# A change to a kernel

A Trainium2 kernel in Tile. Each change is traced through the code before it is run; then its result is given, and at the end why.

## The inputs

From the reference program:

~~~python
D_MODEL = 1024
BATCH = 1
SEQ = 512
DEPTH = 2
HGRN_WIDTH = D_MODEL // 2
HGRN_HEAD_DIM = 128
HGRN_HEADS = HGRN_WIDTH // HGRN_HEAD_DIM
HGRN_CHUNK = 64
HGRN_PROJ = 4 * HGRN_WIDTH
RWKV_WIDTH = D_MODEL // 2
RWKV_HEAD_DIM = 64
RWKV_HEADS = RWKV_WIDTH // RWKV_HEAD_DIM
RWKV_DECAY_LORA = 64
RWKV_AAA_LORA = 64
RWKV_GATE_LORA = 128
RWKV_LN_EPS = 64e-5
RWKV_PROJ = 3 * RWKV_WIDTH + RWKV_DECAY_LORA + RWKV_AAA_LORA + RWKV_GATE_LORA
AR_PROJ = HGRN_PROJ + RWKV_PROJ
ATTN_HEADS = 8
ATTN_HEAD_DIM = D_MODEL // ATTN_HEADS
MOBA_BLOCK = 256
MOBA_TOPK = 3
MOBA_QCHUNK = 64
ROPE_THETA = 10000.0
D_FF = 4 * D_MODEL
PLE_DIM = 256
N_EVEN = (DEPTH + 1) // 2
N_ODD = DEPTH // 2
NORM_EPS = 1e-6
kernel_name = 'hybrid_hgrn2_rwkv7_moba_trunk'
_drawn_inputs = setup_inputs
def setup_inputs(seed: int = 0) -> dict:
    key = jax.random.key(seed)
    ks = iter(jax.random.split(key, 40))
    def normal(shape, scale):
        return jax.random.normal(next(ks), shape, jnp.float32) * scale
    def gain(shape):
        return 1.0 + normal(shape, 0.05)
    D = D_MODEL
    mix_w = HGRN_WIDTH + RWKV_WIDTH
    return {
        'x': normal((BATCH, SEQ, D), 1.0),
        'p': normal((DEPTH, BATCH, SEQ, PLE_DIM), 1.0),
        'attn_norm': gain((DEPTH, D)),
        'mlp_norm': gain((DEPTH, D)),
        'w_in_ar': normal((N_EVEN, D, AR_PROJ), D ** -0.5),
        'w_out_ar': normal((N_EVEN, mix_w, D), mix_w ** -0.5),
        'hgrn_lb': normal((DEPTH + 1, HGRN_WIDTH), 0.5),
        'hgrn_onorm': gain((N_EVEN, HGRN_WIDTH)),
        'rwkv_mu': jax.random.uniform(next(ks), (N_EVEN, RWKV_PROJ), jnp.float32),
        'rwkv_w0': jax.random.uniform(next(ks), (N_EVEN, RWKV_WIDTH), jnp.float32, -3.0, 1.0),
        'rwkv_w2': normal((N_EVEN, RWKV_DECAY_LORA, RWKV_WIDTH), 0.1 * RWKV_DECAY_LORA ** -0.5),
        'rwkv_a0': normal((N_EVEN, RWKV_WIDTH), 0.5),
        'rwkv_a2': normal((N_EVEN, RWKV_AAA_LORA, RWKV_WIDTH), 0.1 * RWKV_AAA_LORA ** -0.5),
        'rwkv_g2': normal((N_EVEN, RWKV_GATE_LORA, RWKV_WIDTH), RWKV_GATE_LORA ** -0.5),
        'rwkv_kk': 0.85 + normal((N_EVEN, RWKV_WIDTH), 0.05),
        'rwkv_ka': 1.0 + normal((N_EVEN, RWKV_WIDTH), 0.05),
        'rwkv_rk': normal((N_EVEN, RWKV_WIDTH), 0.1),
        'rwkv_ln_w': gain((N_EVEN, RWKV_WIDTH)),
        'rwkv_ln_b': normal((N_EVEN, RWKV_WIDTH), 0.02),
        'w_qkv': normal((N_ODD, D, 3 * D), D ** -0.5),
        'w_o_attn': normal((N_ODD, D, D), D ** -0.5),
        'q_norm': gain((N_ODD, ATTN_HEAD_DIM)),
        'k_norm': gain((N_ODD, ATTN_HEAD_DIM)),
        'w_up': normal((DEPTH, D, D_FF), D ** -0.5),
        'w_down': normal((DEPTH, D_FF, D), D_FF ** -0.5),
        'ple_proj': normal((DEPTH, PLE_DIM, D), PLE_DIM ** -0.5),
        'ple_norm': gain((DEPTH, D)),
        'ple_gate': normal((DEPTH, D, D), D ** -0.5),
    }
def setup_inputs(seed=0):
    import zlib
    import numpy as np
    out = dict(_drawn_inputs(seed))
    spreads = {}
    factors = {'hgrn_lb': 3.842,
     'hgrn_onorm': 2.952,
     'rwkv_w2': 8.0,
     'rwkv_a2': 4.176,
     'rwkv_kk': 8.0,
     'rwkv_ka': 3.068,
     'rwkv_ln_w': 3.198,
     'rwkv_ln_b': 7.805,
     'q_norm': 8.0,
     'k_norm': 8.0,
     'ple_norm': 2.725}
    for name, (base, spread) in spreads.items():
        noise = np.random.default_rng([zlib.crc32(name.encode()), seed]).standard_normal(out[name].shape)
        drawn = base * np.exp(spread * noise) if base else spread * noise
        out[name] = jnp.asarray(drawn.astype(out[name].dtype))
    for name, factor in factors.items():
        out[name] = (out[name] * factor).astype(out[name].dtype)
    return out
~~~

## The kernel

This version passes the check below. Parts that the changes do not touch are left out, as marked.

~~~python
import math
from contextlib import ExitStack
import numpy as np
import concourse.bass as bass
import concourse.tile as tile
from concourse import mybir
from concourse._compat import with_exitstack
F32 = mybir.dt.float32
F32R = mybir.dt.float32r
F16 = mybir.dt.float16
BF16 = mybir.dt.bfloat16
I32 = mybir.dt.int32
U8 = mybir.dt.uint8
AF = mybir.ActivationFunctionType
OP = mybir.AluOpType
# ... lines 16 to 23 stand in the diff
NJ = S // P
KAPPA = math.exp(-0.5)
EPS = 1e-6
# ... lines 27 to 29 left out
VEC = {}
# ... lines 31 to 45 left out
def host_constants():
    c = np.zeros((P, NCST), np.float32)
    def put(name, a):
        o, n = CST[name]
        c[:, o:o + n] = a.reshape(P, n)
    i = np.arange(P)
    s, t = i[:, None], i[None, :]
    same = (s // 64) == (t // 64)
# ... lines 54 to 74 left out
W_ORDER = ([("in", c) for c in range(N_IN)] + [("ple0", c) for c in range(2)] + [("out", c) for c in range(8)]
           + [("mlp0", c) for c in range(64)] + [("gate0", c) for c in range(8)]
# ... lines 77 to 82 stand in the diff
    seq = [("u", 0)]
    for g in range(1, NG):
        seq += [("u", g), ("d", g - 1)]
    return seq + [("d", NG - 1)]
def host_weights(inp):
    def tiles(w):
        k, n = w.shape
        c = WU * P // k
        return w.reshape(k // P, P, n // c, c).transpose(2, 1, 0, 3).reshape(n // c, P, WU)
    out = np.empty((NW, P, WU), np.float32)
    def put(name, blocks):
# ... lines 94 to 104 stand in the diff
        order += [hp, 8 + hp, 16 + hp]
    put("qkv", [qkv[c] for c in order])
    put("o", tiles(inp["w_o_attn"][0]))
# ... lines 108 to 117 left out
def host_vectors(inp):
    v = np.zeros((P, NVEC), np.float32)
    def put(name, a):
        o, n = VEC[name]
        v[:, o:o + n] = a.reshape(n, P).T
# ... lines 123 to 136 left out
    lora[:, 2] = inp["rwkv_g2"][0]
    return v, lora
@with_exitstack
def trunk(ctx, tc, wts, xT, pT, vecs, lora, cst, rope, out, upto="all", dbg=None, mode=None):
# ... lines 141 to 155 stand in the diff
        o, _ = VEC[name]
        return (vec if t is None else t)[:, o + i:o + i + 1]
# ... lines 158 to 160 left out
    ident = cc("ident")
    vech = const.tile([P, NVEC], F32, name="vech")
    V.tensor_scalar(vech, vec, 0.5, None, op0=OP.mult)
    ones = const.tile([P, 1], F32, name="ones")
    V.memset(ones, 1.0)
    id16 = const.tile([P, P], F16, name="id16")
    V.tensor_copy(id16, ident)
# ... lines 168 to 199 stand in the diff
        a = small.tile([P, n], F32, name=f"ra_{tag}")
        V.tensor_scalar(a.bitcast(I32), m.bitcast(I32), 1, None, op0=OP.logical_shift_right)
        V.tensor_scalar(y.bitcast(I32), a.bitcast(I32), -1.0, MAGIC, op0=OP.mult, op1=OP.add)
        for _ in range(3):
            V.tensor_mul(a, y, y)
            V.scalar_tensor_tensor(a, a, -0.5, m, op0=OP.mult, op1=OP.mult)
# ... lines 206 to 213 stand in the diff
        else:
            A.activation(h, src, AF.Copy, scale=scale)
            V.scalar_tensor_tensor(l, src, scale, h.bitcast(F32), op0=OP.mult, op1=OP.subtract)
        return h, l
    class Stats:
        def __init__(self, n, cols=1, width=512):
            self.n, self.cols, self.i = n, cols, 0
            self.ps = pst.tile([P, 512], F32, name="pst")
        def add(self, sq, rhs):
            for j in range(NJ):
                T.matmul(self.ps[:, j * self.cols:(j + 1) * self.cols], sq[:, j * P:(j + 1) * P], rhs,
                         start=(self.i == 0 and j == 0), stop=(self.i == self.n - 1),
                         skip_group_check=True)
            self.i += 1
        def rs(self, scale, eps, tag, floor=None):
            c = NJ * self.cols
            m = small.tile([P, c], F32, name=f"m_{tag}")
            if floor is None:
                V.tensor_scalar(m, self.ps[:, :c], scale, eps, op0=OP.mult, op1=OP.add)
# ... lines 233 to 238 stand in the diff
            full = nrm.tile([P, S], F32, name="bc")
            V.tensor_copy(full.rearrange("p (c w) -> p c w", w=P // cols),
                          rt[:, :, None].to_broadcast([P, NJ * cols, P // cols]))
        for j in range(NJ):
            lhs = full[:, j * P:(j + 1) * P] if cols > 1 else rt[:, j:j + 1].to_broadcast([P, P])
# ... lines 244 to 255 stand in the diff
        def E(name="e", bufs=EB, shape=None, dt=F32):
            return ex.tile(shape or [P, S], dt, name=name, bufs=bufs)
        def Hh():
# ... lines 259 to 268 stand in the diff
            nc.scalar.dma_start(t, cst[:, CST[nm][0]:CST[nm][0] + S])
            t16 = mp.tile([P, S], BF16, name=nm)
            G.tensor_copy(t16, t)
            sm.append(t16)
# ... lines 273 to 292 left out
        c1 = mp.tile([P, 4], F32, name="c1")
        V.tensor_scalar(c1, lb, 0.5, 0.5, op0=OP.mult, op1=OP.add)
        c2 = mp.tile([P, 4], F32, name="c2")
# ... lines 296 to 314 stand in the diff
        lwa = mp.tile([P, S], F32, name="lwa")
        sg = mp.tile([P, S], F32, name="sg")
        def lora_evac(i, ps):
            r = mixed(12 + i, ps, "e")
            if i == 0:
                A.activation(lwa[:64], r[:64], AF.Tanh)
                V.tensor_copy(lwa[64:], r[64:])
            else:
                th = E()
                A.activation(th, r, AF.Tanh, scale=0.5)
                G.tensor_scalar(sg, th, 0.5, 0.5, op0=OP.mult, op1=OP.add)
        AZ = mp.tile([P, 2, 2, 2, P], F32, name="AZ")
        BZ = mp.tile([P, 2, 2, 2, P], F32, name="BZ")
# ... lines 328 to 331 left out
        hs = [slice(0, 64), slice(64, 128)]
        def c8(t):
            return t.rearrange("p (c t) -> p c t", t=64)
# ... lines 335 to 341 stand in the diff
        o_b = {}
# ... lines 343 to 349 stand in the diff
            G.tensor_scalar(th, th, 0.5, 0.5, op0=OP.mult, op1=OP.add)
            c = E()
            V.tensor_tensor_scan(c, s64, th, 0.0, op0=OP.mult, op1=OP.add)
            pd = E("pd", 1, [P, 8, 65])
            G.memset(pd[:, :, 0:1], 1.0)
# ... lines 355 to 361 stand in the diff
            kk = E()
            A.activation(kk, k, AF.Copy, scale=vcol("kk", hp))
            sq = E()
            A.activation(sq, kk, AF.Square)
# ... lines 366 to 379 stand in the diff
            G.tensor_scalar(ta, ta, -0.5, -0.5, op0=OP.mult, op1=OP.add)
            G.tensor_mul(ta, ta, kk)
            bh = ta
            V.tensor_mul(bh, bh, pi)
            al = E()
# ... lines 385 to 420 stand in the diff
                V.copy_predicated(XT, m8[:, 0, None, :].to_broadcast([P, 4, P]), n16)
                A.copy(X, four(lambda i: XT[:, i, :], lambda i: id16))
                for l in range(1, 6):
                    pp = E("pp", 1, [P, 4, P], F16)
                    A.copy(pp, four(lambda i: n16[:, i, :], lambda i: X[:, i, :]))
                    ps1 = four(lambda i: XT[:, i, :], lambda i: pp[:, i, :])
# ... lines 427 to 451 stand in the diff
                MU = E("MU", 1, [P, 2, 2, P])
                A.copy(MU.rearrange("p a x (h f) -> p a h x f", h=2),
# ... lines 454 to 460 stand in the diff
                        T.matmul(o, BZ[:, a, 0, c_, :], MU[:, a, 1, :], start=True, stop=False)
                        T.matmul(o, BZ[:, a, 1, c_, :], TOK[a][:, 1, :], start=False, stop=True)
                    pv = ps.rearrange("p (x c f) -> p x c f", x=2, c=2)
                    for h in range(2):
                        V.tensor_tensor(GB[hs[h], 2 * a:2 * a + 2, hs[h]], pv[hs[h], 0, :, hs[h]],
                                        cc("istack")[hs[h], None, :].to_broadcast([64, 2, 64]), op=OP.add)
                        for c_ in range(2):
# ... lines 468 to 484 stand in the diff
                    if c_ == 0:
# ... lines 486 to 497 stand in the diff
                    T.matmul(ps[:, c_ * 64:c_ * 64 + 64], SB[:, ch, :], rh_[:, ch * 64:ch * 64 + 64], start=True, stop=True)
# ... lines 499 to 505 stand in the diff
            sq = E()
            A.activation(sq, yc, AF.Square)
# ... lines 508 to 540 stand in the diff
            V.tensor_scalar(ff, ff, TINY, None, op0=OP.max)
            A.activation(ff, ff, AF.Ln)
# ... lines 543 to 556 stand in the diff
                d = Hh()
                G.tensor_tensor(w(d), w(b), w(b)[:, :, H - 1:H].to_broadcast([P, n, 2 * H]), op=OP.subtract)
                A.activation(w(d)[:, :, H:], w(d)[:, :, H:], AF.Exp)
# ... lines 560 to 566 stand in the diff
                V.copy_predicated(at, m8[:, l, None, :].to_broadcast([P, NJ, P]), j4(ps))
            d = Hh()
            G.tensor_tensor(j4(d), j4(b), j4(b)[:, :, P - 1:P].to_broadcast([P, NJ, P]), op=OP.subtract)
            A.activation(d, d, AF.Exp, scale=-1.0)
            G.tensor_mul(d, d, k)
            A.activation(b, b, AF.Exp)
# ... lines 573 to 584 stand in the diff
            V.tensor_copy(st_[:, :P], ps[:, :P])
# ... lines 586 to 689 stand in the diff
        def up(g):
            nonlocal pos
            for c in range(4):
                def evac(m, ps):
                    r = tmp.tile([P, S], F32, name="r")
                    V.scalar_tensor_tensor(r, ps, 0.0, rb, op0=OP.max, op1=OP.mult)
                    A.activation(r, r, AF.Square)
                    hs[g, c] = split(hid, r, "hid")
                gemm(wnext(f"mlp{l}", pos), xg, evac)
                pos += 1
        def down(g):
            nonlocal pos
            for c in range(4):
                def evac(m, ps):
# ... lines 704 to 710 stand in the diff
            (up if kind == "u" else down)(g)
# ... lines 712 to 718 stand in the diff
                A.activation(t, ps, AF.Tanh, scale=0.5)
# ... lines 720 to 726 stand in the diff
        return st, xg
    def attention(st, xg):
        ph = ExitStack()
        ap = ph.enter_context(tc.tile_pool(name="ap", bufs=1))
        ax = ph.enter_context(tc.tile_pool(name="ax", bufs=2))
        rt, rb = norm_finish(st, "n")
# ... lines 733 to 735 left out
        for nm in ("qn", "kn"):
            tab[nm] = ap.tile([P, 2, S], F32, name=f"t{nm}")
# ... lines 738 to 742 left out
        res = {}
# ... lines 744 to 752 left out
        def qk_evac(ps, nm):
            u = ax.tile([P, S], F32, name="u", bufs=3)
            V.tensor_mul(u, ps, rb)
            sq = ax.tile([P, S], F32, name="sq", bufs=1)
            A.activation(sq, u, AF.Square)
            s2 = Stats(1)
            s2.add(sq, ones)
            r = s2.rs(1.0 / P, EPS, nm)
            if nm == "qn":
# ... lines 762 to 775 stand in the diff
                V.reduce_max(mx, ps[:, :n], axis=AX.X)
                V.tensor_scalar(mx, mx, sc[:, i:i + 1], -1.0, op0=OP.mult, op1=OP.mult)
                pt = ax.tile([P, n], F32, name=f"pt{i}")
# ... lines 779 to 781 left out
                G.tensor_scalar(pt, pt, sm, None, op0=OP.mult)
                pts.append(pt)
# ... lines 784 to 799 stand in the diff
                t["q"], t["sc"] = qk_evac(ps, "qn")
            def evk(m, ps):
                t["k"] = qk_evac(ps, "kn")
# ... lines 803 to 809 stand in the diff
                A.copy(t["v"], pt.rearrange("p (j t) -> p j t", t=P))
            for n, ev in enumerate((evq, evk, evv)):
                gemm(wnext("qkv", 3 * h + n), xg, ev)
# ... lines 813 to 827 stand in the diff
    c, rope = host_constants()
    v, lora = host_vectors(inp)
# ... lines 830 to 835 left out
def kernel(**inputs):
# ... lines 837 to 840 left out
    for name, a in host_arrays(inputs).items():
        arrays[f"in_{name}_dram"] = a
        args.append(nc.dram_tensor(f"in_{name}_dram", a.shape, mybir.dt.from_np(a.dtype), kind="ExternalInput").ap())
    args.append(nc.dram_tensor("out_0_dram", OUT_SHAPE, F32, kind="ExternalOutput").ap())
# ... lines 845 to 849 left out
~~~

## The check

Each version is built for the chip and then run in the instruction-level simulator with its race detector on. The run must end, and the outputs must be finite and agree with the reference within bounds. A version can fail by a data race, a semaphore race, a deadlock, NaN or inf, wrong values, a read of memory that it has not written, or a refusal by the build. The simulator fills memory that was never written with NaN and refuses most reads of bytes that still belong to an earlier tile. Tile gives a tile its slot at its first write; tiles of one tag take their slots in the order in which the code first writes them, while other ready work may be reordered; a deadlock over slots is found when the kernel is built.

## Change 1, to the kernel above

~~~diff
--- before.py
+++ after.py
@@ -16,8 +16,9 @@
 AX = mybir.AxisListType
 PSUM = bass.MemoryType.PSUM
 WU = 1024
-EB = 8
-HB = 6
+EB = 9
+HB = 8
+OFS = 3000
 P = 128
 S = 512
 D = 1024
@@ -77,6 +78,8 @@
            + [("qkv", c) for c in range(N_QKV)] + [("ple1", c) for c in range(2)] + [("o", c) for c in range(8)]
            + [("mlp1", c) for c in range(64)] + [("gate1", c) for c in range(8)])
 NW = len(W_ORDER)
+WI = {(nm, h): 4 * g + h for g, nm in enumerate("qfigrkv") for h in range(4)}
+WI["l", 0], WI["l", 1] = 28, 29
 W_INDEX = {n: i for i, n in enumerate(W_ORDER)}
 NG = 8
 def mlp_order():
@@ -94,11 +97,10 @@
         for c, b in enumerate(blocks):
             out[W_INDEX[(name, c)]] = b
     win = tiles(inp["w_in_ar"][0])
-    order = [28, 29]
-    for h in range(4):
-        order += [16 + h, 20 + h, 24 + h, 4 + h, h, 8 + h, 12 + h]
-    put("in", [win[c] for c in order])
-    put("out", tiles(inp["w_out_ar"][0]))
+    put("in", win)
+    qkv = tiles(inp["w_qkv"][0])
+    wo = inp["w_out_ar"][0].reshape(2, 4, P, D)
+    put("out", [b for h in range(4) for b in tiles(wo[:, h].reshape(2 * P, D))])
     qkv = tiles(inp["w_qkv"][0])
     order = []
     for hp in range(8):
@@ -141,15 +143,18 @@
     nc = tc.nc
     V, A, G, T = nc.vector, nc.scalar, nc.gpsimd, nc.tensor
     const = ctx.enter_context(tc.tile_pool(name="const", bufs=1))
-    wraw = ctx.enter_context(tc.tile_pool(name="wraw", bufs=2))
-    wsp = ctx.enter_context(tc.tile_pool(name="wsp", bufs=3))
     small = ctx.enter_context(tc.tile_pool(name="small", bufs=4))
     nrm = ctx.enter_context(tc.tile_pool(name="nrm", bufs=1))
-    pj = ctx.enter_context(tc.tile_pool(name="pj", bufs=3, space=PSUM))
+    pj = ctx.enter_context(tc.tile_pool(name="pj", bufs=2, space=PSUM))
     pst = ctx.enter_context(tc.tile_pool(name="pst", bufs=1, space=PSUM))
-    pm = ctx.enter_context(tc.tile_pool(name="pm", bufs=4, space=PSUM))
+    pmh = ctx.enter_context(tc.tile_pool(name="pmh", bufs=2, space=PSUM))
+    pmr = ctx.enter_context(tc.tile_pool(name="pmr", bufs=3, space=PSUM))
+    xp = ctx.enter_context(tc.tile_pool(name="xp", bufs=1))
+    x = [xp.tile([P, S], F32, name=f"x{k}") for k in range(8)]
     vec = const.tile([P, NVEC], F32, name="vec")
     nc.scalar.dma_start(vec, vecs)
+    for k in range(8):
+        (nc.sync if k % 2 else nc.scalar).dma_start(x[k], xT[:, k, :])
     cs = const.tile([P, NKEEP], F32, name="cs")
     nc.scalar.dma_start(cs, cst[:, :NKEEP])
     def vcol(name, i=0, t=None):
@@ -168,32 +173,35 @@
     def dump(name, t):
         if dbg is not None and name in dbg:
             nc.sync.dma_start(dbg[name], t)
-    wpos = [0]
+    W = {}
     def wnext(name, c):
         i = W_INDEX[(name, c)]
-        assert i == wpos[0], (name, c, i, wpos)
-        wpos[0] += 1
-        raw = wraw.tile([P, WU], F32, name="wr")
-        nc.sync.dma_start(raw, wts[i])
-        hi = wsp.tile([P, WU], F32R, name="whi")
-        lo = wsp.tile([P, WU], F32R, name="wlo")
-        A.copy(hi, raw)
-        V.tensor_sub(lo, raw, hi.bitcast(F32))
-        return hi, lo
+        parts = []
+        n = W["parts"]
+        u = WU // n
+        for z in range(n):
+            raw = W["raw"].tile([P, u], F32, name="wr")
+            nc.sync.dma_start(raw, wts[i, :, z * u:z * u + u])
+            hi = W["split"].tile([P, u], F32R, name="whi")
+            lo = W["split"].tile([P, u], F32R, name="wlo")
+            A.copy(hi, raw)
+            V.tensor_sub(lo, raw, hi.bitcast(F32))
+            parts.append((hi, lo))
+        return parts
     def mm3(ps, wh, wl, xh, xl, first, last):
         T.matmul(ps, wh, xh, start=first, stop=False)
         T.matmul(ps, wh, xl, start=False, stop=False)
         T.matmul(ps, wl, xh, start=False, stop=last)
-    def gemm(w, acts, evac, nk=8, korder=None):
-        hi, lo = w
+    def gemm(w, acts, evac, nk=8):
         width = WU // nk
         ntile = width // P
-        korder = korder or list(range(nk))
+        per = nk // len(w)
         for m in range(ntile):
             ps = pj.tile([P, S], F32, name="pj")
-            for n, k in enumerate(korder):
-                sl = slice(k * width + m * P, k * width + m * P + P)
-                mm3(ps, hi[:, sl], lo[:, sl], acts[k][0], acts[k][1], n == 0, n == nk - 1)
+            for k in range(nk):
+                hi, lo = w[k // per]
+                o = (k % per) * width + m * P
+                mm3(ps, hi[:, o:o + P], lo[:, o:o + P], acts[k][0], acts[k][1], k == 0, k == nk - 1)
             evac(m, ps)
     def rsqrt(m, n, tag):
         y = small.tile([P, n], F32, name=f"rs_{tag}")
@@ -206,8 +214,9 @@
             V.scalar_tensor_tensor(y, a, 1.5, y, op0=OP.add, op1=OP.mult)
         return y
     def split(pool, src, tag, scale=None):
-        h = pool.tile([P, S], F32R, name=f"{tag}")
-        l = pool.tile([P, S], F32R, name=f"{tag}")
+        kw = {"bufs": 4} if tag == "os" else {}
+        h = pool.tile([P, S], F32R, name=tag, **kw)
+        l = pool.tile([P, S], F32R, name=tag, **kw)
         if scale is None:
             A.copy(h, src)
             V.tensor_sub(l, src, h.bitcast(F32))
@@ -233,6 +242,23 @@
             else:
                 V.tensor_scalar(m, self.ps[:, :c], floor, None, op0=OP.max)
             return rsqrt(m, c, tag)
+    class NormAcc:
+        def __init__(self, ring):
+            self.ring, self.t = ring, None
+        def add(self, src, eng="act"):
+            sq = nrm.tile([P, S], F32, name="acc") if self.t is None else self.ring()
+            if eng == "act":
+                A.activation(sq, src, AF.Square)
+            else:
+                V.tensor_mul(sq, src, src)
+            if self.t is None:
+                self.t = sq
+            else:
+                G.tensor_add(self.t, self.t, sq)
+        def rs(self, tag):
+            st = Stats(1)
+            st.add(self.t, ones)
+            return st.rs(1.0 / D, EPS, tag)
     def bcast_rows(rt, cols, pool, tag):
         ps = pool.tile([P, S], F32, name=tag)
         if cols > 1:
@@ -244,12 +270,12 @@
             T.matmul(ps[:, j * P:(j + 1) * P], lhs, ident, start=True, stop=True)
         return ps
     def norm_finish(st, tag):
-        rt = st.rs(1.0 / D, EPS, tag)
+        rt = st.rs(tag)
         ps = bcast_rows(rt, 1, pj, "pj")
         rb = nrm.tile([P, S], F32, name="rb")
         A.copy(rb, ps)
         return rt, rb
-    def layer0_mixer(actp, op):
+    def layer0_mixer(actp):
         ph = ExitStack()
         mp = ph.enter_context(tc.tile_pool(name="mp", bufs=1))
         ex = ph.enter_context(tc.tile_pool(name="ex", bufs=2))
@@ -259,10 +285,12 @@
             return ex.tile([P, S], F32, name="h", bufs=HB)
         m8 = mp.tile([P, 13, P], U8, name="m8")
         lo_, n_ = CST["lev"]
-        for i in range(13):
-            t = E("hw", 2, [P, P])
-            nc.scalar.dma_start(t, cst[:, lo_ + i * P:lo_ + i * P + P])
-            G.tensor_copy(m8[:, i, :], t)
+        m8f = m8.rearrange("p l t -> p (l t)")
+        for i in range(0, 13 * P, S):
+            n = min(S, 13 * P - i)
+            t = E()
+            nc.scalar.dma_start(t[:, :n], cst[:, lo_ + i:lo_ + i + n])
+            G.tensor_copy(m8f[:, i:i + n], t[:, :n])
         sm = []
         for nm in ("s64", "s128"):
             t = E()
@@ -296,19 +324,15 @@
         V.tensor_scalar(c2, lb, -0.5, 0.5, op0=OP.mult, op1=OP.add)
         marks = cc("ar").rearrange("p (x t) -> p x t", x=2)
         xs = []
-        st = Stats(8)
+        st = NormAcc(E)
         for k in range(8):
-            xt = E()
-            nc.sync.dma_start(xt, xT[:, k, :])
-            xs.append(split(actp, xt, "act", vcol("an0", k)))
-            sq = Hh()
-            A.activation(sq, xt, AF.Square)
-            st.add(sq, ones)
+            xs.append(split(actp, x[k], "act", vcol("an0", k)))
+            st.add(x[k], "act" if k % 2 else "dve")
         rt, rb = norm_finish(st, "n")
         def mixed(mi, ps, name):
             u = E()
             V.tensor_mul(u, ps, rb)
-            r = E(name, 2 if name == "v" else 1) if name != "e" else E()
+            r = E(name, 2) if name != "e" else E()
             A.activation(r, u, AF.Copy, scale=vcol("mu", mi, vecm))
             V.scalar_tensor_tensor(r[:, 1:], u[:, :S - 1], vcol("mu", mi), r[:, 1:], op0=OP.mult, op1=OP.add)
             return r
@@ -335,7 +359,7 @@
         def j4(t):
             return t.rearrange("p (j t) -> p j t", t=P)
         def four(lhs, rhs):
-            ps = pm.tile([P, S], F32, name="pm")
+            ps = pmr.tile([P, S], F32, name="pmr")
             for i in range(4):
                 T.matmul(ps[:, i * P:i * P + P], lhs(i), rhs(i), start=True, stop=True)
             return ps.rearrange("p (i t) -> p i t", i=4)
@@ -343,7 +367,7 @@
         def rwkv(hp, r, k, v):
             lw = E("lw", 1, [P, 3, P])
             nc.scalar.dma_start(lw, lora[:, :, hp * P:hp * P + P])
-            ps = pm.tile([P, S], F32, name="pm")
+            ps = pmr.tile([P, S], F32, name="pmr")
             T.matmul(ps, lw[:, 0, :], lwa, start=True, stop=True)
             th = E()
             A.activation(th, ps, AF.Tanh, bias=vcol("w0", hp, vech), scale=0.5)
@@ -355,7 +379,7 @@
             A.activation(pd[:, :, 1:], c8(c), AF.Exp, scale=-KAPPA)
             A.activation(c, c, AF.Exp, scale=KAPPA)
             pi = c
-            ps = pm.tile([P, S], F32, name="pm")
+            ps = pmr.tile([P, S], F32, name="pmr")
             T.matmul(ps, lw[:, 1, :], lwa, start=True, stop=True)
             ta = E()
             A.activation(ta, ps, AF.Tanh, bias=vcol("a0", hp, vech), scale=0.5)
@@ -366,14 +390,14 @@
             st = Stats(1, 2)
             st.add(sq, cc("hsel"))
             rk = st.rs(None, None, "kk", floor=1e-24)
-            ps = bcast_rows(rk, 2, pm, "pm")
+            ps = bcast_rows(rk, 2, pmr, "pmr")
             V.tensor_mul(kk, kk, ps)
             kh = E()
             G.tensor_scalar(kh, ta, vcol("ka", hp, vech), vcol("ka", hp, vhm), op0=OP.mult, op1=OP.add)
             G.tensor_mul(kh, kh, k)
             bo = E("bo", 1)
             V.scalar_tensor_tensor(bo, r, vcol("rk", hp), kh, op0=OP.mult, op1=OP.mult)
-            ps = pm.tile([P, S], F32, name="pm")
+            ps = pmr.tile([P, S], F32, name="pmr")
             T.matmul(ps, cc("bones"), bo, start=True, stop=True)
             V.tensor_mul(bo, v, ps)
             V.tensor_mul(kh, kh, pi)
@@ -385,36 +409,42 @@
             G.tensor_tensor(c8(al), c8(kk), pd[:, :, 0:64], op=OP.mult)
             y = E("y", 1)
             rh_ = E("rh", 1)
+            G.tensor_tensor(c8(rh_), c8(r), pd[:, :, 1:65], op=OP.mult)
             mb = marks[:, None, :, :].to_broadcast([P, 2, 2, P])
             for g in range(2):
                 gs = slice(g * 256, g * 256 + 256)
                 for h in range(2):
                     A.copy(AZ[hs[h], :, h, 0, :], j4(al[hs[h], gs]))
-                    V.tensor_tensor(AZ[hs[h], :, h, 1, :].rearrange("p j (c t) -> p j c t", t=64),
-                                    r[hs[h], gs].rearrange("p (j c t) -> p j c t", c=2, t=64),
-                                    pd[hs[h], 4 * g:4 * g + 4, 1:65].rearrange("p (j c) t -> p j c t", c=2), op=OP.mult)
+                    A.copy(AZ[hs[h], :, h, 1, :], j4(rh_[hs[h], gs]))
                 NA, KA, TOK = [], [], []
                 for a in range(2):
                     j = 2 * g + a
                     js = slice(j * P, j * P + P)
                     for lst, src, nm in ((NA, bh, "NA"), (KA, kh, "KA")):
-                        ps = pm.tile([P, S], F32, name="pm")
+                        ps = pmr.tile([P, S], F32, name="pmr")
                         T.matmul(ps, src[:, js], AZ[:, a].rearrange("p h x t -> p (h x t)"), start=True, stop=True)
-                        t = E(nm, 3, [P, 2, 2, P])
+                        t = E(nm, 4 if nm == "NA" else 3, [P, 2, 2, P])
                         V.tensor_tensor(t, ps.rearrange("p (h x t) -> p h x t", h=2, x=2), mb, op=OP.mult)
                         lst.append(t)
-                    ps = pm.tile([P, S], F32, name="pm")
-                    for n, src in enumerate((al, v, bh, kh)):
+                    ps = pmr.tile([P, S], F32, name="pmr")
+                    for n, src in enumerate((al, v)):
                         T.transpose(ps[:, n * P:n * P + P], src[:, js], ident)
-                    t = E("TOK", 3, [P, 3, P])
+                    t = E("TOK", 4, [P, 3, P])
                     A.copy(t[:, 0:2, :], ps[:, :256].rearrange("p (x f) -> p x f", x=2))
-                    for c_ in range(2):
-                        A.copy(BZ[hs[c_], a, :, c_, :], ps[hs[c_], 256:].rearrange("p (x f) -> p x f", x=2))
                     TOK.append(t)
                 pk = [(a, h) for a in range(2) for h in range(2)]
+                ps = pmr.tile([P, S], F32, name="pmr")
+                for i, (a, h) in enumerate(pk):
+                    T.matmul(ps[:, i * 64:i * 64 + 64], KA[a][:, h, 0, :], TOK[a][:, 1, hs[h]], start=True, stop=True)
+                for a in range(2):
+                    A.copy(TOK[a][:, 2, :], ps[:, a * P:a * P + P])
+                ps = pmr.tile([P, S], F32, name="pmr")
+                for i, (a, h) in enumerate(pk):
+                    T.matmul(ps[hs[h], a * P:a * P + P], TOK[a][:, 1, hs[h]], KA[a][:, h, 1, :], start=True, stop=True)
+                A.copy(y[:, gs], ps[:, :256])
                 n16 = E("n16", 1, [P, 4, P], F16)
                 for a in range(2):
-                    G.tensor_copy(n16[:, 2 * a:2 * a + 2, :], NA[a][:, :, 0, :])
+                    A.copy(n16[:, 2 * a:2 * a + 2, :], NA[a][:, :, 0, :])
                 X = E("X", 1, [P, 4, P], F16)
                 XT = E("XT", 1, [P, 4, P], F16)
                 V.tensor_copy(XT, id16[:, None, :].to_broadcast([P, 4, P]))
@@ -427,25 +457,20 @@
                     ps2 = four(lambda i: pp[:, i, :], lambda i: XT[:, i, :])
                     V.copy_predicated(X, m8[:, 7 + l, None, :].to_broadcast([P, 4, P]), ps1)
                     V.copy_predicated(XT, m8[:, l, None, :].to_broadcast([P, 4, P]), ps2)
-                tt = E("tt", 1, [P, 4, P])
-                G.tensor_copy(tt, X)
-                ps = pm.tile([P, S], F32, name="pm")
+                tt = E("tt", 2, [P, 4, P])
+                A.copy(tt, X)
+                ps = pmr.tile([P, S], F32, name="pmr")
                 for i, (a, h) in enumerate(pk):
                     T.matmul(ps[:, i * P:i * P + P], NA[a][:, h, 0, :], tt[:, i, :], start=True, stop=False)
                     T.matmul(ps[:, i * P:i * P + P], id16, id16, start=False, stop=True)
-                er = E("er", 1, [P, 4, P], F16)
+                er = E("pp", 1, [P, 4, P], F16)
                 V.tensor_sub(er, ps.rearrange("p (i t) -> p i t", i=4), tt)
-                ps = pm.tile([P, S], F32, name="pm")
+                ps = pmr.tile([P, S], F32, name="pmr")
                 for i in range(4):
                     T.matmul(ps[:, i * P:i * P + P], er[:, i, :], XT[:, i, :], start=True, stop=False)
                     T.matmul(ps[:, i * P:i * P + P], id16, XT[:, i, :], start=False, stop=True)
                 A.copy(tt, ps.rearrange("p (i t) -> p i t", i=4))
-                ps = pm.tile([P, S], F32, name="pm")
-                for i, (a, h) in enumerate(pk):
-                    T.matmul(ps[:, i * 64:i * 64 + 64], KA[a][:, h, 0, :], TOK[a][:, 1, hs[h]], start=True, stop=True)
-                for a in range(2):
-                    A.copy(TOK[a][:, 2, :], ps[:, a * P:a * P + P])
-                ps = pm.tile([P, S], F32, name="pm")
+                ps = pmr.tile([P, S], F32, name="pmr")
                 for i, (a, h) in enumerate(pk):
                     T.matmul(ps[:, i * P:i * P + P].rearrange("p (x f) -> p x f", x=2), tt[:, i, :],
                              TOK[a][:, 0::2, hs[h]], start=True, stop=True)
@@ -454,7 +479,13 @@
                        ps.rearrange("p (a h x f) -> p a h x f", a=2, h=2, x=2))
                 HS = E("HS", 1, [P, 4, 64])
                 for a in range(2):
-                    ps = pm.tile([P, S], F32, name="pm")
+                    j = 2 * g + a
+                    ps = pmr.tile([P, S], F32, name="pmr")
+                    for n, src in enumerate((bh, kh)):
+                        T.transpose(ps[:, n * P:n * P + P], src[:, j * P:j * P + P], ident)
+                    for c_ in range(2):
+                        A.copy(BZ[hs[c_], a, :, c_, :], ps[hs[c_], :256].rearrange("p (x f) -> p x f", x=2))
+                    ps = pmr.tile([P, S], F32, name="pmr")
                     T.matmul(ps[:, :256], MU[:, a, 0, :], BZ[:, a, 0].rearrange("p c f -> p (c f)"), start=True, stop=True)
                     for c_ in range(2):
                         o = ps[:, 256 + c_ * P:256 + c_ * P + P]
@@ -468,17 +499,15 @@
                             ch = 4 * g + 2 * a + c_
                             V.tensor_scalar(HS[hs[h], 2 * a + c_, :], pv[hs[h], 1, c_, hs[h]],
                                             pd[hs[h], ch, 64:65], None, op0=OP.mult)
-                ps = pm.tile([P, S], F32, name="pm")
+                ps = pmr.tile([P, S], F32, name="pmr")
                 for i, (a, h) in enumerate(pk):
                     T.matmul(ps[hs[h], a * P:a * P + P], MU[:, a, 0, hs[h]], NA[a][:, h, 1, :], start=True, stop=True)
-                for h in range(2):
-                    V.tensor_tensor(j4(rh_[hs[h], gs]), j4(ps[hs[h], :256]), AZ[hs[h], :, h, 1, :], op=OP.add)
-                ps = pm.tile([P, S], F32, name="pm")
+                V.tensor_add(rh_[:, gs], rh_[:, gs], ps[:, :256])
+                ps = pmr.tile([P, S], F32, name="pmr")
                 for i, (a, h) in enumerate(pk):
                     o = ps[hs[h], a * P:a * P + P]
-                    T.matmul(o, MU[:, a, 1, hs[h]], NA[a][:, h, 1, :], start=True, stop=False)
-                    T.matmul(o, TOK[a][:, 1, hs[h]], KA[a][:, h, 1, :], start=False, stop=True)
-                A.copy(y[:, gs], ps[:, :256])
+                    T.matmul(o, MU[:, a, 1, hs[h]], NA[a][:, h, 1, :], start=True, stop=True)
+                V.tensor_add(y[:, gs], y[:, gs], ps[:, :256])
                 for c_ in range(4 * g, 4 * g + 4):
                     if c_ == 7:
                         continue
@@ -486,12 +515,12 @@
                         for h in range(2):
                             V.tensor_copy(SB[hs[h], 1, hs[h]], HS[hs[h], 0, :])
                         continue
-                    ps = pm.tile([P, S], F32, name="pm")
+                    ps = pmr.tile([P, S], F32, name="pmr")
                     T.matmul(ps[:, :P], GB[:, c_ - 4 * g, :], SB[:, c_, :], start=True, stop=True)
                     for h in range(2):
                         V.scalar_tensor_tensor(SB[hs[h], c_ + 1, hs[h]], ps[hs[h], hs[h]], pd[hs[h], c_, 64:65],
                                                HS[hs[h], c_ - 4 * g, :], op0=OP.mult, op1=OP.add)
-                ps = pm.tile([P, S], F32, name="pm")
+                ps = pmr.tile([P, S], F32, name="pmr")
                 f = 1 if g == 0 else 0
                 for c_ in range(f, 4):
                     ch = 4 * g + c_
@@ -499,7 +528,7 @@
                 yg = y[:, g * 256 + f * 64:g * 256 + 256]
                 V.tensor_add(yg, yg, ps[:, f * 64:256])
             dump(f"y{hp}", y)
-            ps = pm.tile([P, S], F32, name="pm")
+            ps = pmr.tile([P, S], F32, name="pmr")
             T.matmul(ps, cc("cmat"), y, start=True, stop=True)
             yc = E()
             A.copy(yc, ps)
@@ -508,33 +537,30 @@
             st = Stats(1, 2)
             st.add(sq, cc("hsel"))
             rl = st.rs(1.0 / 64, LN_EPS, "ln")
-            ps = bcast_rows(rl, 2, pm, "pm")
+            ps = bcast_rows(rl, 2, pmr, "pmr")
             V.tensor_mul(yc, yc, ps)
             G.tensor_scalar(yc, yc, vcol("lnw", hp), vcol("lnb", hp), op0=OP.mult, op1=OP.add)
             G.tensor_add(yc, yc, bo)
-            ps = pm.tile([P, S], F32, name="pm")
+            ps = pmr.tile([P, S], F32, name="pmr")
             T.matmul(ps, lw[:, 2, :], sg, start=True, stop=True)
-            ob = op.tile([P, S], F32, name=f"ob{hp}")
+            ob = E()
             V.tensor_mul(ob, yc, ps)
             dump(f"ob{hp}", ob)
-            o_b[hp] = ob
-        KS = [mp.tile([P, S], F32, name=f"KS{i}") for i in range(2)]
-        QS = [mp.tile([P, S], F32, name=f"QS{i}") for i in range(2)]
+            o_b[hp] = split(ex, ob, "os")
+        KS = [mp.tile([P, S], F32, name=f"KS{i}") for i in range(1)]
+        QS = [mp.tile([P, S], F32, name=f"QS{i}") for i in range(1)]
         for t in KS + QS:
             G.memset(t, 0.0)
         o_a = {}
-        def hgrn(h, q, ff, iv, g):
+        def hgrn(h, q, ff, iv, gproj):
             vt = E("vt", 1, [P, NJ, P])
-            ps = pm.tile([P, S], F32, name="pm")
+            ps = pmh.tile([P, S], F32, name="pmh")
             for j in range(NJ):
                 T.transpose(ps[:, j * P:j * P + P], iv[:, j * P:j * P + P], ident)
             A.copy(vt, j4(ps))
             th = Hh()
             A.activation(th, q, AF.Tanh)
             V.scalar_tensor_tensor(q, th, 1.0, q, op0=OP.add, op1=OP.mult)
-            th = Hh()
-            A.activation(th, g, AF.Tanh)
-            V.scalar_tensor_tensor(g, th, 1.0, g, op0=OP.add, op1=OP.mult)
             V.tensor_scalar(ff, ff, c2[:, h:h + 1], c1[:, h:h + 1], op0=OP.mult, op1=OP.add)
             k = Hh()
             G.tensor_scalar(k, ff, -1.0, 1.0, op0=OP.mult, op1=OP.add)
@@ -543,14 +569,14 @@
             b = Hh()
             V.tensor_tensor_scan(b, s128, ff, 0.0, op0=OP.mult, op1=OP.add)
             at = E("at", 1, [P, NJ, P])
-            ps = pm.tile([P, S], F32, name="pm")
+            ps = pmh.tile([P, S], F32, name="pmh")
             for j in range(NJ):
                 js = slice(j * P, j * P + P)
                 T.matmul(ps[:, js], k[:, js], q[:, js], start=True, stop=True)
             V.tensor_tensor(at, j4(ps), ident[:, None, :].to_broadcast([P, NJ, P]), op=OP.mult)
             for l in range(7):
                 H = 1 << l
-                ks, qs = KS[l % 2], QS[l % 2]
+                ks, qs = KS[0], QS[0]
                 n = S // (2 * H)
                 def w(t):
                     return t.rearrange("p (n t) -> p n t", t=2 * H)
@@ -560,7 +586,7 @@
                 A.activation(w(d)[:, :, :H], w(d)[:, :, :H], AF.Exp, scale=-1.0)
                 V.tensor_tensor(w(qs)[:, :, H:], w(d)[:, :, H:], w(q)[:, :, H:], op=OP.mult)
                 V.tensor_tensor(w(ks)[:, :, :H], w(d)[:, :, :H], w(k)[:, :, :H], op=OP.mult)
-                ps = pm.tile([P, S], F32, name="pm")
+                ps = pmh.tile([P, S], F32, name="pmh")
                 for j in range(NJ):
                     js = slice(j * P, j * P + P)
                     T.matmul(ps[:, js], ks[:, js], qs[:, js], start=True, stop=True)
@@ -573,12 +599,12 @@
             eb = small.tile([P, NJ], F32, name="eb")
             V.tensor_copy(eb, b[:, P - 1::P])
             V.tensor_mul(q, b, q)
-            ps = pm.tile([P, S], F32, name="pm")
+            ps = pmh.tile([P, S], F32, name="pmh")
             for j in range(3):
                 T.transpose(ps[:, j * P:j * P + P], d[:, j * P:j * P + P], ident)
             kt = Hh()
             A.copy(kt[:, :3 * P], ps[:, :3 * P])
-            ps = pm.tile([P, S], F32, name="pm")
+            ps = pmh.tile([P, S], F32, name="pmh")
             for j in range(3):
                 T.matmul(ps[:, j * P:j * P + P], kt[:, j * P:j * P + P], vt[:, j, :], start=True, stop=True)
             st_ = Hh()
@@ -586,104 +612,118 @@
             for j in range(1, 3):
                 V.scalar_tensor_tensor(st_[:, j * P:j * P + P], st_[:, j * P - P:j * P], eb[:, j:j + 1],
                                        ps[:, j * P:j * P + P], op0=OP.mult, op1=OP.add)
-            ps = pm.tile([P, S], F32, name="pm")
+            ps = pmh.tile([P, S], F32, name="pmh")
             for j in range(NJ):
                 js = slice(j * P, j * P + P)
                 T.matmul(ps[:, js], vt[:, j, :], at[:, j, :], start=True, stop=(j == 0))
                 if j:
                     T.matmul(ps[:, js], st_[:, j * P - P:j * P], q[:, js], start=False, stop=True)
-            o = op.tile([P, S], F32, name=f"oa{h}")
+            o = Hh()
             A.copy(o, ps)
             sq = Hh()
             A.activation(sq, o, AF.Square)
             st = Stats(1)
             st.add(sq, ones)
             ro = st.rs(1.0 / P, EPS, "on")
-            ps = bcast_rows(ro, 1, pm, "pm")
+            ps = bcast_rows(ro, 1, pmh, "pmh")
             V.scalar_tensor_tensor(o, o, vcol("on", h), ps, op0=OP.mult, op1=OP.mult)
+            g = gproj()
+            th = Hh()
+            A.activation(th, g, AF.Tanh)
+            V.scalar_tensor_tensor(g, th, 1.0, g, op0=OP.add, op1=OP.mult)
             G.tensor_mul(o, o, g)
             dump(f"oa{h}", o)
-            o_a[h] = o
-        wc = [0]
-        def proj(evac):
-            gemm(wnext("in", wc[0]), xs, lambda m, ps: evac(ps))
-            wc[0] += 1
+            o_a[h] = split(ex, o, "os")
+        acc, xg = NormAcc(E), []
+        def proj(c, evac):
+            gemm(wnext("in", c), xs, lambda m, ps: evac(ps))
         for i in range(2):
-            proj(lambda ps: lora_evac(i, ps))
+            proj(WI["l", i], lambda ps: lora_evac(i, ps))
+        t = {}
+        def proj_rkv(h):
+            for n, nm in enumerate("rkv"):
+                def evac(ps):
+                    t[nm, h] = mixed(4 * n + h, ps, nm)
+                with tc.high_priority(offset=OFS):
+                    proj(WI[nm, h], evac)
+        def proj_h(nm, h):
+            def evac(ps):
+                u = Hh()
+                if nm == "i":
+                    V.tensor_mul(u, ps, rb)
+                else:
+                    V.scalar_tensor_tensor(u, ps, 0.5, rb, op0=OP.mult, op1=OP.mult)
+                if nm == "f":
+                    A.activation(u, u, AF.Tanh)
+                t[nm, h] = u
+            proj(WI[nm, h], evac)
+            return t[nm, h]
+        def out_piece(h):
+            for c in range(2):
+                def evac(m, ps):
+                    k = 4 * c + m
+                    V.tensor_add(x[k], x[k], ps)
+                    if h == 3:
+                        post(k, acc, actp, "act", vcol("mn0", k), xg)
+                gemm(wnext("out", 2 * h + c), [o_a[h], o_b[h]], evac, nk=2)
+        proj_rkv(0)
         for h in range(4):
-            t = {}
-            def ev_rkv(nm, n):
-                def evac(ps):
-                    t[nm] = mixed(4 * n + h, ps, nm)
-                return evac
-            def ev_h(nm):
-                def evac(ps):
-                    u = E("h" + nm, 1)
-                    if nm == "i":
-                        V.tensor_mul(u, ps, rb)
-                    else:
-                        V.scalar_tensor_tensor(u, ps, 0.5, rb, op0=OP.mult, op1=OP.mult)
-                    if nm == "f":
-                        A.activation(u, u, AF.Tanh)
-                    t["h" + nm] = u
-                return evac
-            for n, nm in enumerate("rkv"):
-                proj(ev_rkv(nm, n))
-            rwkv(h, t["r"], t["k"], t["v"])
-            for nm in "fqig":
-                proj(ev_h(nm))
-            hgrn(h, t["hq"], t["hf"], t["hi"], t["hg"])
+            with tc.high_priority(offset=OFS):
+                rwkv(h, t["r", h], t["k", h], t["v", h])
+            for nm in "fqi":
+                proj_h(nm, h)
+            if h < 3:
+                proj_rkv(h + 1)
+            hgrn(h, t["q", h], t["f", h], t["i", h], lambda: proj_h("g", h))
+            if h:
+                out_piece(h - 1)
+        out_piece(3)
         ph.close()
-        return [o_a[h] for h in range(4)] + [o_b[h] for h in range(4)]
-    def ple(l):
+        return acc, xg
+    def ple(l, plp):
         pl = [plp.tile([P, S], F32, name=f"ple{m}") for m in range(8)]
         ps_ = []
         for k in range(2):
             t = tmp.tile([P, S], F32, name="r")
             nc.scalar.dma_start(t, pT[l, :, k, :])
             ps_.append(split(act2, t, "act2"))
-        st = Stats(8)
+        st = NormAcc(lambda: tmp.tile([P, S], F32, name="xsq"))
         def evac(m, ps):
             A.copy(pl[m], ps)
-            sq = tmp.tile([P, S], F32, name="xsq")
-            A.activation(sq, pl[m], AF.Square)
-            st.add(sq, ones)
+            st.add(pl[m])
         for c in range(2):
             gemm(wnext(f"ple{l}", c), ps_, lambda m, ps: evac(4 * c + m, ps), nk=2)
-        rt = st.rs(1.0 / D, EPS, "n")
+        rt = st.rs("n")
         V.tensor_scalar(rt, rt, 0.5, None, op0=OP.mult)
         rb = bcast_rows(rt, 1, pj, "pj")
         for m in range(8):
             V.scalar_tensor_tensor(pl[m], pl[m], vcol(f"pn{l}", m), rb, op0=OP.mult, op1=OP.mult)
         return pl
     act = ctx.enter_context(tc.tile_pool(name="act", bufs=16))
-    opl = ctx.enter_context(tc.tile_pool(name="opl", bufs=1))
-    of = layer0_mixer(act, opl)
+    def post(m, st, pool, tag, scale, dst):
+        st.add(x[m])
+        dst.append(split(pool, x[m], tag, scale))
+    with ExitStack() as wph:
+        W["raw"] = wph.enter_context(tc.tile_pool(name="wraw0", bufs=3))
+        W["split"] = wph.enter_context(tc.tile_pool(name="wsp0", bufs=3))
+        W["parts"] = 2
+        st, xg = layer0_mixer(act)
     if upto == "mix0":
         return
+    W["parts"] = 1
+    W["raw"] = ctx.enter_context(tc.tile_pool(name="wraw", bufs=3))
+    W["split"] = ctx.enter_context(tc.tile_pool(name="wsp", bufs=4))
     act2 = ctx.enter_context(tc.tile_pool(name="act2", bufs=16))
     tmp = ctx.enter_context(tc.tile_pool(name="tmp", bufs=2))
-    plp = ctx.enter_context(tc.tile_pool(name="plp", bufs=1))
-    o = [split(act, t, "act") for t in of]
-    x = []
-    for k in range(8):
-        x.append(opl.tile([P, S], F32, name="oa%d" % k if k < 4 else "ob%d" % (k - 4)))
-        nc.scalar.dma_start(x[k], xT[:, k, :])
-    def post(m, st, pool, tag, scale, dst):
-        sq = tmp.tile([P, S], F32, name="xsq")
-        A.activation(sq, x[m], AF.Square)
-        st.add(sq, ones)
-        dst.append(split(pool, x[m], tag, scale))
     def proj_out(name, acts, l):
-        st, xg = Stats(8), []
+        st, xg = NormAcc(lambda: tmp.tile([P, S], F32, name="xsq")), []
         for c in range(8):
             def evac(m, ps):
                 V.tensor_add(x[c], x[c], ps)
-                post(c, st, act2, "act2", vcol(f"mn{l}", c), xg)
+                post(c, st, act, "act", vcol(f"mn{l}", c), xg)
             gemm(wnext(name, c), acts, evac)
         return st, xg
-    def mlp(l, st, xg):
-        rt, rb = norm_finish(st, "n")
+    def mlp(l, rb, xg):
         hs, pos, xs = {}, 0, []
         ph = ExitStack()
         hid = ph.enter_context(tc.tile_pool(name="hid", bufs=20))
@@ -704,7 +744,7 @@
                     k = 2 * c + m
                     V.tensor_add(x[k], x[k], ps)
                     if g == NG - 1:
-                        xs.append(split(act, x[k], "act"))
+                        xs.append(split(act2, x[k], "act2"))
                 gemm(wnext(f"mlp{l}", pos), [hs[g, i] for i in range(4)], evac, nk=4)
                 pos += 1
         for kind, g in mlp_order():
@@ -712,7 +752,7 @@
         ph.close()
         return xs
     def gate(l, xs, pl):
-        st, xg = (Stats(8), []) if l == 0 else (None, None)
+        st, xg = (NormAcc(lambda: tmp.tile([P, S], F32, name="xsq")), []) if l == 0 else (None, None)
         for k in range(8):
             def evac(m, ps):
                 t = tmp.tile([P, S], F32, name="r")
@@ -720,7 +760,7 @@
                 V.scalar_tensor_tensor(t, t, 1.0, pl[k], op0=OP.add, op1=OP.mult)
                 V.tensor_add(x[k], x[k], t)
                 if l == 0:
-                    post(k, st, act2, "act2", vcol("an1", k), xg)
+                    post(k, st, act, "act", vcol("an1", k), xg)
                 else:
                     nc.sync.dma_start(out[:, k, :], x[k])
             gemm(wnext(f"gate{l}", k), xs, evac)
@@ -762,14 +802,14 @@
                 sc = small.tile([P, NJ], F32, name="sc")
                 V.tensor_scalar(sc, r, P ** -0.5, None, op0=OP.mult)
                 return rotate(u, nm), sc
-            pb = bcast_rows(r, 1, pm, "pm")
+            pb = bcast_rows(r, 1, pmr, "pmr")
             V.tensor_mul(u, u, pb)
             return rotate(u, nm)
         def head(h, q, sc, k, v):
             pts = []
             for i in range(NJ):
                 n = (i + 1) * P
-                ps = pm.tile([P, S], F32, name="pm")
+                ps = pmr.tile([P, S], F32, name="pmr")
                 T.matmul(ps[:, :n], q[:, i * P:n], k[:, :n], start=True, stop=False)
                 T.matmul(ps[:, i * P:n], idb, cb, start=False, stop=True)
                 mx = small.tile([P, 1], F32, name="mx")
@@ -784,16 +824,16 @@
             pv = []
             for j in range(NJ):
                 n = (NJ - j) * P
-                ps = pm.tile([P, S], F32, name="pm")
+                ps = pmr.tile([P, S], F32, name="pmr")
                 for i in range(j, NJ):
                     T.transpose(ps[:, (i - j) * P:(i - j + 1) * P], pts[i][:, j * P:j * P + P], ident)
                 t = ax.tile([P, n], F32, name=f"pv{j}")
                 A.copy(t, ps[:, :n])
                 pv.append(t)
-            ps = pm.tile([P, S], F32, name="pm")
+            ps = pmr.tile([P, S], F32, name="pmr")
             for j in range(NJ):
                 T.matmul(ps[:, j * P:], v[:, j, :], pv[j], start=j == 0, stop=j == NJ - 1)
-            res[h] = split(act, ps, "act")
+            res[h] = split(act2, ps, "act2")
         for h in range(8):
             t = {}
             def evq(m, ps):
@@ -803,7 +843,7 @@
             def evv(m, ps):
                 u = ax.tile([P, S], F32, name="u", bufs=3)
                 V.tensor_mul(u, ps, rb)
-                pt = pm.tile([P, S], F32, name="pm")
+                pt = pmr.tile([P, S], F32, name="pmr")
                 for j in range(NJ):
                     T.transpose(pt[:, j * P:j * P + P], u[:, j * P:j * P + P], ident)
                 t["v"] = ax.tile([P, NJ, P], F32, name="vt")
@@ -813,15 +853,18 @@
             head(h, t["q"], t["sc"], t["k"], t["v"])
         ph.close()
         return [res[h] for h in range(8)]
-    pl = ple(0)
-    st, xg = proj_out("out", o, 0)
-    xs = mlp(0, st, xg)
-    st, xg = gate(0, xs, pl)
+    with tc.tile_pool(name="plp", bufs=1) as plp:
+        _, rb = norm_finish(st, "n")
+        pl = ple(0, plp)
+        xs = mlp(0, rb, xg)
+        st, xg = gate(0, xs, pl)
     o = attention(st, xg)
-    pl = ple(1)
-    st, xg = proj_out("o", o, 1)
-    xs = mlp(1, st, xg)
-    gate(1, xs, pl)
+    with tc.tile_pool(name="plp", bufs=1) as plp:
+        pl = ple(1, plp)
+        st, xg = proj_out("o", o, 1)
+        _, rb = norm_finish(st, "n")
+        xs = mlp(1, rb, xg)
+        gate(1, xs, pl)
 OUT_SHAPE = (P, 8, S)
 def host_arrays(inputs):
     inp = {k: np.asarray(v) for k, v in inputs.items()}
~~~

### Trace

1. Hunks in order.
- Constants: `EB` 9, `HB` 8, `OFS`.
- `WI` names the "in" tiles. On the host, "in" is unpermuted and "out" is cut per head.
- PSUM pools: `pj` 2, `pst` 1, `pmh` 2, `pmr` 3. `x[k]` is loaded at the top.
- `wnext` and `gemm` work in parts. `split` gives tag "os" 4 slots.
- `NormAcc` uses tag "acc" in `nrm` (1 slot). `norm_finish` calls `st.rs(tag)`.
- `m8` is loaded through "e". Tags r, k, v get 2 slots.
- `rwkv`: `rh_` and `y` are written early, the BZ transposes move, `er` takes tag "pp", `ob` takes "e".
- `hgrn`: one KS/QS pair, `o` and the projections take tag "h", `g` is late.
- The driver loop gains `out_piece` and `high_priority`.
- `proj_out`, `mlp`, `gate` and attention: act and act2 swap; `plp` is scoped and passed to `ple`, and `norm_finish` comes before `ple(0)`.

2. PSUM: 2+1+2+3 = 8 tiles of 2 KiB, one tag per pool, which is exactly the 8 banks. The new matmul `ps[hs[h], a*P:a*P+P]` has `start=True, stop=True` and accumulates nothing. The Trainium skill, "PSUM — Partial Sum Buffer", states that `first_mm` clears bits and not data, so block a=0 survives block a=1.

3. Host layout.
- The old order used 16+h, 20+h, 24+h for r, k, v, and 4+h, h, 8+h, 12+h for f, q, i, g. `WI` over "qfigrkv" gives q=h, f=4+h, i=8+h, g=12+h, r=16+h, the same tiles.
- For "out", `wo[:, h]` holds rows 128h and 512+128h, matching `[o_a[h], o_b[h]]`. With k=256, c=512, each head yields 2 tiles.
- With `nk=2` and 2 parts, `per`=1, width=512, `o = m*P`, m=0..3, inside u=512.
- With `nk=8`, `per`=4, and k=5 reads part 1 at offset 128, global column 640. The indices agree.

4. `m8` loop: i=0, 512, 1024, 1536 with n=512, 512, 512, 128, a total of 1664 = 13·128. Only `t[:, :n]` is written and read.

5. RWKV algebra.
- `rh_` = r·pd[1:65] is copied into AZ, then `V.tensor_add(rh_[:, gs], ...)` adds the PSUM term. This is the old sum.
- `y[:, gs]` is written by `A.copy` from the TOK·KA term before the MU·NA term is added.
- The last read of `pp` (l=5, `ps1` and `ps2`) precedes the write of `er`, so one slot serves both.
- The BZ transposes fill `ps[:, :256]`, and the copy reads that range.

6. Single KS/QS pair: do stale halves matter? At level l only `qs` second halves and `ks` first halves are fresh. The wanted entries pair a first-half s with a second-half t, both fresh. Each output entry depends on one column of each operand, and `copy_predicated` selects by `m8[:, l]`. The stale columns are finite, since the memset wrote them first, and both exponents are at most 0. The mask constants are left out.

7. Tag "h", 8 slots. One head allocates f, q, i, th, k, b, d×7, d, kt, st_, o, sq, g, th.
- f dies at the scan, th dies at once, and i dies at the `vt` transposes.
- During the levels q, k, b and one d are live. At the output matmul q and st_ are live. At the end o, g and th are live.
- f, q, i of head h+1 follow that th in write order, so they take no slot ahead of it.
- The peak need is about 5, under 8.

8. Tag "os", 4 slots. The code order is ob0 (2 tiles), oa0 (2), ob1, oa1, with `out_piece(0)` written after `hgrn(1)`. Can ob1's split wait on a release that never comes?
- It needs `out_piece(0)`'s matmuls, which need oa0, ob0, a `pj` tile and "whi"/"wlo"/"wr" tiles.
- Order on those tags: l0, l1, r0, k0, v0, f0, q0, i0, r1, k1, v1, g0, f1, q1, i1, r2, k2, v2, g1, out0.
- So out0 is first written after g1's tiles, and g1's `pj` tile needs only a free bank.

9. Run the chain from step 8 at h=1.
- f1, q1, i1 evacuate into "h" after th of head 0, with `hgrn(0)` finishing on free "os" slots.
- r2, k2, v2 go through `mixed`, where `u = E()` is tag "e". In code order `ob = E()` of `rwkv(1)` precedes these three. Its first write needs only an "e" slot, and it then stays live until its split.
- Tags r, k, v have 2 slots. r0, k0, v0 were released in `rwkv(0)`, so r2, k2, v2 find room beside r1, k1, v1.
- g1's evac writes `u = Hh()`, ordered after o and sq of head 1. Those depend on `pmh`, "h", `vt` and `at`, none of which needs "os".
- `Stats(1)` "on" of head 1 comes after o and sq. It follows "ln" of `rwkv(1)` on `pst`, which precedes ob1's split.
- out0 needs one of the 2 `pj` slots, and v2's and g1's are both released.

10. Out0's evac is `V.tensor_add(x[k], x[k], ps)`, which needs no slot for h<3. Its 8 `pj` tiles cycle freely, its last matmul releases the four "os" tiles, and ob1 then oa1 take them. The same holds at h=2 and h=3, where ob3 waits for out2, written after g3. `out_piece(3)` then reads ob3 and oa3. `ob1` holds one "e" slot of 9 while waiting, and `o` holds one "h" slot. No cycle lies in the printed dataflow. Head h+1's `rwkv` needs "e" slots but runs with 8.

11. Weight slots: with 2 parts and 3 slots per tag, one gemm holds at most 2 "whi" and 2 "wlo" tiles, which fits.

12. Tag "act", 16 slots.
- `xs` fills all 16 until g3's matmuls, the last projection. `post` at h=3 comes in `out_piece(3)`, after g3.
- In `ple(0)`, act2 holds 4 tiles, released before `down` writes 16.
- `gate(0)` writes act after the last `up` has released xg.
- Attention reads act and writes act2.
- `ple(1)` splits into `act2` while all 16 slots hold `res[0..7]`.

13. Follow that last item.
- `res[h] = split(act2, ps, "act2")` makes 2×8 = 16 live tiles in `tile_pool(name="act2", bufs=16)`. Their last readers are the gemms of `proj_out("o", o, 1)`, and each of the 8 gemms reads all 16.
- `ple(1)` comes first in code: `ps_.append(split(act2, t, "act2"))` asks for tiles 17 to 20 of that tag. These come after `res[7]` in write order, so they wait until the last "o" gemm (c=7) has read a `res` tile.
- The `ple1` gemms precede the "o" gemms on tags `pj`, "wr", "whi" and "wlo". A `pj` tile is first written by its matmul. The first ple1 `pj` tile needs `ps_[0]`, and the `pj` tiles of "o" are first written after it.
- The cycle: the ple split waits for an act2 slot, the slot waits for the "o" matmuls, those wait in `pj` order behind the ple1 matmul, and that waits for the split.
- Before the change `res` was in "act". Act2 then held attention's `xg`, released by the last qkv gemm, so the split found room.

14. Remaining places.
- "acc" with 1 slot: `acc` is first written in `out_piece(3)`, after the first accumulator was read. It is read by `norm_finish` before `ple(0)` writes the next.
- In layer 1, ple's accumulator is read by `st.rs("n")` before `proj_out` writes.
- The SBUF total cannot be formed, because several allocations are left out.
- The Trainium skill does not describe `tc.high_priority`, and the verdict does not rest on it.

15. Weighing. The values, indices and mixer rings close in steps 2 to 12. The act2 cycle of step 13 follows from 16 live tiles in 16 slots and the write order of the `pj` tag, on every schedule, and a deadlock over slots is found at build. A refusal for SBUF space could come earlier but is not shown by the printed lines. The forecast is a deadlock reported when the kernel is built.

Verdict before the run: it deadlocks (chance of passing: 4 in 100).

### Result

The version deadlocked.

~~~text
DeadlockException: Deadlock detected!
Tile whi_10134 (needed by I-10136, InstTensorCopy from kernel.py::187) is waiting for a slot of tag 'whi' (without tag= or offset=, a tile's tag is its name) of pool 'wsp' (bufs=4); all of that tag's slots are held by whi_10057, whi_10095, whi_9924, whi_9973.
Tile wr_10249 (needed by I-10250, InstDMACopy from kernel.py::184) is waiting for a slot of tag 'wr' (without tag= or offset=, a tile's tag is its name) of pool 'wraw' (bufs=3); all of that tag's slots are held by wr_10132, wr_10171, wr_10210.
Tile act2_9912 (needed by I-9914, InstTensorCopy from kernel.py::221) is waiting for a slot of tag 'act2' (without tag= or offset=, a tile's tag is its name) of pool 'act2' (bufs=16); all of that tag's slots are held by act2_8164, act2_8165, act2_8411, act2_8412, act2_8658, act2_8659, act2_8905, act2_8906, act2_9152, act2_9153, act2_9399, act2_9400, act2_9646, act2_9647, act2_9893, act2_9894.
If the tiles on a line above must be live at the same time, raise bufs= for their tag or give some of them another tag.
  line 888, in kernel: with tile.TileContext(nc) as tc:
~~~

## Trying a fix

Step 13 found this: act2_9912 is the split in `ple(1)`, and the sixteen act2 holders are `res`; "whi" and "wr" queue behind it. The layer 1 split needs slots free after attention: "act" qualifies. Layer 0 must keep "act2", because `xg` then fills "act".

~~~diff
--- before.py
+++ after.py
@@ -687,5 +687,5 @@
             t = tmp.tile([P, S], F32, name="r")
             nc.scalar.dma_start(t, pT[l, :, k, :])
-            ps_.append(split(act2, t, "act2"))
+            ps_.append(split(act2, t, "act2") if l == 0 else split(act, t, "act"))
         st = NormAcc(lambda: tmp.tile([P, S], F32, name="xsq"))
         def evac(m, ps):
~~~

The last qkv gemm releases attention's 16 "act" tiles, so the four ple tiles find room. The ple1 gemms free them before `proj_out` needs all 16 for `post`. Both pools keep their size, so no space is added. The remaining risk is a fault that the deadlock hid, such as wrong values or a race in the reworked mixer, and it weighs moderately because steps 2 to 12 hold. Chance of passing: 77 in 100.

The patched version passed the check.

The patched version passed, so the slot cycle is cured for the check, and no second fault showed there; it was not run on a chip. The patch cures the fault and keeps the change's "act"/"act2" swap. It gives up little: the layer 1 ple splits wait for attention's last qkv gemm, as before change 1. Raising "act2" to 20 slots is another place to mend, at the cost of four more 2 KiB tiles per partition; it was not tried, and the printed lines do not show whether SBUF has that room.

## Why change 1 failed

The rule that decides the case comes from the stated check: a tile waits for a free slot of its tag, and tiles of one tag are first written in code order. When the readers that would free a slot write tiles of another tag, here `pj`, that come later in that tag's order than the tile which the waiting tile's own reader writes, the wait cannot be met. Before change 1 the ple line was the same, but `res` was in "act", so attention's `xg` freed "act2" in time.

On a chip. The build stops while the instructions are being ordered, so no program exists and nothing reaches a chip.

The trace in hindsight. Step 13 decided it, and its account of the cycle holds. Its `pj` link follows from the write-order rule; the message shows the `act2`, `whi` and `wr` waits. Step 6 rested on left-out mask constants, and step 14 left the SBUF total open. The patched version keeps all of these, the "os", "h" and "e" rings of steps 7 to 10 and the uses of `tc.high_priority` included, so those doubts are settled for the build and the simulator only.

To carry over. When a change swaps which pool tag a producer writes, list every other allocation on that tag, unchanged lines included, between the producer and its last reader. If the live tiles leave fewer slots of `bufs` than such an allocation needs, and its consumers precede those readers in the write order of another tag, it closes a slot cycle.
